# A change to a kernel

A Trainium2 kernel in raw Bass. Each change is traced through the code before it is run; then its result is given, and at the end why.

## The inputs

From the reference program:

~~~python
D_MODEL = 1024
BATCH = 1
SEQ = 512
DEPTH = 2
CONV_CH = D_MODEL // 2
CONV_WIDTH = 31
DIFF_HEADS = 4
DIFF_HEAD_DIM = (D_MODEL // 2) // DIFF_HEADS // 2
DIFF_QK = 2 * DIFF_HEADS * DIFF_HEAD_DIM
DIFF_V = DIFF_HEADS * 2 * DIFF_HEAD_DIM
ROPE_THETA = 500000.0
ROT_DIM = DIFF_HEAD_DIM // 4
GDN_HEADS = 4
GDN_HEAD_DIM = (D_MODEL // 2) // GDN_HEADS
GDN_W = GDN_HEADS * GDN_HEAD_DIM
GDN_CONV = 4
GDN_CHUNK = 64
FOX_HEADS = 4
FOX_HEAD_DIM = (D_MODEL // 2) // FOX_HEADS
FOX_W = FOX_HEADS * FOX_HEAD_DIM
Q_BLOCK = 128
D_FF = ((8 * D_MODEL + 3 * 256 - 1) // (3 * 256)) * 256
EVEN_IN = 2 * CONV_CH + 2 * DIFF_QK + DIFF_V
ODD_IN = 4 * GDN_W + 2 * GDN_HEADS + 3 * FOX_W + FOX_HEADS
MIX_W = CONV_CH + DIFF_V
kernel_name = 'hybrid_conformer_diffattn_gdn_fox'
~~~

The reference program's inputs, by name, type and shape:

~~~text
x: float32 [1, 512, 1024]
mix_norm_w: float32 [2, 1024]
ffn_norm_w: float32 [2, 1024]
final_norm_w: float32 [1024]
w_in_even: float32 [1, 1024, 2560]
conv_w: float32 [1, 31, 512]
conv_b: float32 [1, 512]
conv_ln_w: float32 [1, 512]
conv_ln_b: float32 [1, 512]
lambda_q1: float32 [1, 64]
lambda_k1: float32 [1, 64]
lambda_q2: float32 [1, 64]
lambda_k2: float32 [1, 64]
diff_subln_w: float32 [1, 128]
gdn_conv_w: float32 [1, 4, 1536]
w_in_odd: float32 [1, 1024, 3596]
gdn_a_log: float32 [1, 4]
gdn_dt_bias: float32 [1, 4]
gdn_norm_w: float32 [1, 128]
fox_forget_bias: float32 [1, 4]
w_out: float32 [2, 1024, 1024]
w_gate: float32 [2, 1024, 2816]
w_up: float32 [2, 1024, 2816]
w_down: float32 [2, 2816, 1024]
~~~

## The kernel

This version passes the check below. Parts that the changes do not touch are left out, as marked.

~~~python
import math
import numpy as np
import concourse.bass as bass
from concourse import mybir
P = 128
S = 512
D = 1024
NB = S // P
KD = D // P
FF = 2816
KF = FF // P
H = 4
TAPS, GTAPS = 31, 4
TILE = 1024
BIG = -1.0e30
T_IN0 = 0
T_OUT0 = T_IN0 + 20
T_GU0 = T_OUT0 + KD
T_DN0 = T_GU0 + 2 * KF
T_IN1 = T_DN0 + KF
T_OUT1 = T_IN1 + 29
T_GU1 = T_OUT1 + KD
# ... lines 23 to 25 left out
E_OUT0 = E_IN0 + 20
E_GU0 = E_OUT0 + KD
E_DN0 = E_GU0 + 2 * KF
E_IN1 = E_DN0 + KD
E_OUT1 = E_IN1 + 28
E_GU1 = E_OUT1 + KD
# ... lines 32 to 39 stand in the diff
V_CONVB = V_CONVW + 4 * TAPS + 4
V_LNW = V_CONVB + 4
V_LNB = V_LNW + 4
V_SUBLN = V_LNB + 4
V_GCONV = V_SUBLN + 1
V_GNORM = V_GCONV + 12 * GTAPS
# ... lines 46 to 52 stand in the diff
PAD, REP = TAPS - 1, S + 4 * TAP_STEPS - 4
LAG = 6
FILL_STEPS = 75
FOX_RATE = 1.5
NORM_EVERY = 2
LEVELS = [1, 2, 4, 8, 16, 32, 64]
def odd_tile(e):
    return T_IN1 + e + (1 if e >= HEAD_TILE else 0)
# ... lines 61 to 64 left out
HEAD_SLOTS = (("q", 0), ("q", 1))
QK_TILE_1 = T_IN0 + 5
def slot_tile(n):
    return T_IN0 + 6 + n - sum(s[0] == "c" for s in SLOTS[:n])
# ... lines 69 to 77 stand in the diff
        last = SLOTS[n - 1] if n else ("q", 1)
        after = [[], [], [], []]
        if last[0] == "q":
            after[0].append(("rope", last[1]))
        if last[0] == "g" and last[2] == 1:
            after[0].append(("gate", last[1]))
        if 3 <= n < 17:
            after[1].append(("diff_t", n - 3))
        if 2 <= n < 17:
            after[1].append(("diff_w", n - 2))
        if last[0] != "c":
            after[1].append(("lo", QK_TILE_1 + RING if not n else slot_tile(n - 1) + RING))
        if 1 <= n < 17:
            after[2].append(("diff_s", n - 1))
            after[3].append(("diff_m", n - 1))
        if n in (6, 10, 14):
            after[2].append(("diff_v", (n - 6) // 4))
# ... lines 95 to 101 left out
        for part in range(4):
# ... lines 103 to 120 left out
def fox_order():
    order = [("fox_cb", 0), ("fox_s", 0), ("fox_s", 1), ("fox_m", 0), ("fox_m", 1)]
# ... lines 123 to 134 left out
def odd_order():
# ... lines 136 to 145 left out
    order = [("l2", 0), ("tok", 6)] + first + [("tok", 7)]
# ... lines 147 to 157 left out
    norm = [("norm_sq", 0), ("norm_sum", 0), ("norm_ms", 0), ("norm_root", 0), ("norm_rec", 0), ("norm_bc", 0)] + [
# ... lines 159 to 167 left out
def shape_constants():
# ... lines 169 to 180 left out
    half = 8
# ... lines 182 to 193 left out
def build(nc, x_d, w_d, vec_d, row_d, const_d, rope_d, out_d):
# ... lines 195 to 200 left out
    def at(name, shape, dt, offset):
        t = nc.alloc_sbuf_tensor_at(name, [P] + list(shape), dt, offset=offset)
        return t, offset + (int(np.prod(shape)) * size[dt] + 31) // 32 * 32
    base = 16512
    xT, p = at("xT", [KD, S], f32, base)
    raw, p = at("raw", [RAW, TILE], f32, p)
    wring, p = at("wring", [RING, 2, TILE], f32r, p)
    at_H = p
    HH, p = at("HH", [KD, 2, S], f32r, p)
    consts, p = at("consts", [5 + len(LEVELS), P], f32, p)
# ... lines 211 to 216 stand in the diff
    at_small = p
    at_A = p = (p + 2848 + 127) // 128 * 128
    AA, p = at("AA", [KF, 2, S], f32r, p)
    gbuf, p = at("gbuf", [2, S], f32, p)
# ... lines 221 to 227 left out
    lam, q = at("lam", [8], f32, q)
# ... lines 229 to 251 left out
    q = at_M
    rope, q = at("rope", [2 * S + P], f32, q)
    ub1, q = at("ub1", [PAD + S + 2], f32, q)
    reps, q = at("reps", [GROUPS, REP], f32, q)
# ... lines 256 to 261 stand in the diff
    pbuf, q = at("pbuf", [2, 2, S], f32, q)
    wbuf, q = at("wbuf", [2, S], f32, q)
    ub0, q = at("ub0", [PAD + S + 2], f32, q)
    assert q <= at_A + 4 * 2 * S * 4
    ub = (ub0, ub1)
    cw, _ = at("cw", [4 * GROUPS * TAP_STEPS, 32], f32, at_A + 4 * 2 * S * 4)
# ... lines 268 to 271 left out
    oT, osq = qk[:, 0:H], qk[:, H:2 * H]
# ... lines 273 to 283 left out
    cin, _ = at("cin", [S + GTAPS - 1], f32, at_A)
    hrow, _ = at("hrow", [S], f32, at_z)
# ... lines 286 to 288 left out
    G5, _ = at("G5", [5, H, P], f32, at_work)
    gbufs = [[G8[:, n] for n in range(6)], [G8[:, 6], G8[:, 7]] + [G5[:, n] for n in range(4)]]
    St_b = G5[:, 4]
    gsq, _ = at("gsq", [H, S], f32, at_work)
    outT, _ = at("outT", [KD, S], f32, at_H)
# ... lines 294 to 299 left out
    PS = nc.alloc_psum_tensor("PS", [P, 8, S], f32)
    ident, cums, ones = consts[:, 0], consts[:, 1], consts[:, 2]
# ... lines 302 to 307 left out
    def blk(b):
        return slice(b * P, (b + 1) * P)
    def hd(ps_bank):
        return PS[:, ps_bank].rearrange("p (h c) -> p h c", h=H)
    def vcol(n):
        return vec[:, n:n + 1]
    def conv_bank(c):
        return 2 + SLOTS.index(("c", c)) % 2
    sems = {}
    def sem(name):
        if name not in sems:
            sems[name] = nc.alloc_semaphore(name)
# ... lines 320 to 333 stand in the diff
    down_done = sem("down_done")
    out_done = sem("out_done")
    dchain = sem("dve_chain")
    UNITS = [(h, i) for h in range(H) for i in range(NB)]
    FINAL = 4
    QK_BANK = [4, 5] + [2 + n % 2 for n, s in enumerate(SLOTS) if s[0] == "q"]
    QK_TILE = [T_IN0 + 4, T_IN0 + 5] + [slot_tile(n) for n, s in enumerate(SLOTS) if s[0] == "q"]
# ... lines 341 to 343 left out
    SUB_COLS = ((0, 12), (12, 16))
    FOX_T, FOX_V = 2, 3
    block = nc.Block()
# ... lines 347 to 361 stand in the diff
            sp.wait_ge(sem("gated"), c + 1)
            if c in (1, 2):
                sp.wait_ge(sem("conv_mm"), c)
            elif c == 3:
                sp.wait_ge(tile_used, T_OUT0)
            dst = reps3 if c == 3 else reps
# ... lines 368 to 378 stand in the diff
                replicate(REPLICATE_AFTER.index(t))
        with sp.Fori(UNROLLED // RING, N_TILES // RING) as r:
            for j in range(RING):
                behind = (j - RAW) % RING
                done = r if j < RAW else r + 1
                sp.wait_ge(hi_ready[behind], done)
                sp.wait_ge(lo_ready[behind], done)
                src = w_d[bass.ds(r * RING + j, 1)].rearrange("a p c -> (a p) c")
                sp.dma_start(raw[:, j % RAW], src).then_inc(raw_loaded[j % RAW], 16)
        for t in range(N_TILES // RING * RING, N_TILES):
# ... lines 389 to 399 stand in the diff
    def _(pool):
        def lo(t):
            pool.wait_ge(hi_ready[t % RING], slot_round(t))
            if t >= RING:
# ... lines 404 to 431 stand in the diff
            if e == HEAD_TILE - 1:
                lo(T_IN1 + HEAD_TILE + RING)
        pool.wait_ge(sem("gdn_scalars"), 1)
        nc.gpsimd.memset(St_b, 0.0).then_inc(sem("state_zero"), 1)
        for kind, a in odd_order():
            if kind == "evac":
                lo(odd_tile(a) + RING)
            if kind == "gdn":
# ... lines 440 to 443 left out
                    nc.gpsimd.tensor_tensor(vtok[:, i], vtok[:, i], per_head(beta[:, i]), ALU.mult).then_inc(gdn_pool[st], 1)
                if b == STEP_W:
                    pool.wait_ge(gdn_mm[st], j * PE_STEPS + STEP_W - 1)
# ... lines 447 to 483 stand in the diff
        def ffn(s, tg, eg, last):
            g0 = KF * s
            with act.Fori(0, KF // 2) as r:
                for c in range(2):
                    done = r * 2 + (g0 + c + 1)
                    act.wait_ge(evacuated, r * RING + (eg + 2 * c + 1))
                    nc.scalar.activation(gbuf[:, c], gbuf[:, c], ACT.Silu).then_inc(sem("gate_silu"), 1)
                    for u in range(2):
                        j = 2 * c + u
                        t = tg + RING + j
                        if u:
# ... lines 495 to 501 stand in the diff
            whole = KF // RING - (1 if last else 0)
# ... lines 503 to 517 stand in the diff
                act.wait_ge(sem("diff_max"), u + 1)
                if u >= 2 and m == 0:
                    act.wait_ge(sem("diff_w"), u - 1)
# ... lines 521 to 523 left out
        def wt_copy(u, sem_t, sem_c, dst, bank, sem_pv):
# ... lines 525 to 528 left out
            nc.scalar.activation(dst[:, h % 2, 0:i + 1, blk(i)],
                                 PS[:, bank, 0:(i + 1) * P].rearrange("p (j c) -> p j c", c=P),
                                 ACT.Copy).then_inc(sem(sem_c), 1)
        for kind, a in even_order():
            if kind == "qk" and a == (0, 0):
                act.wait_ge(sem("masks_loaded"), 16)
                nc.scalar.activation(mask16[:, 0], ident, ACT.Copy).then_inc(sem("mask16"), 1)
                nc.scalar.activation(mask16[:, 1], cmask, ACT.Copy).then_inc(sem("mask16"), 1)
# ... lines 537 to 540 left out
            elif kind == "v_evac":
                act.wait_ge(sem("lam_sum"), 1)
                nc.scalar.activation(lam[:, 4:6], PS[:, 6, 0:2], ACT.Exp).then_inc(sem("lam_exp"), 1)
            elif kind == "qk_evac":
                hi(QK_TILE[a] + RING)
            elif kind == "gate_evac":
                c, m = SLOTS[a][1:]
                hi(slot_tile(a) + RING)
                if m:
                    act.wait_ge(evacuated, slot_tile(a) + 1)
                    nc.scalar.activation(sqb[:, c % 2], sqb[:, c % 2], ACT.Sigmoid).then_inc(sem("gate_sig"), 1)
            elif kind == "conv_evac":
                act.wait_ge(sem("conv_mm"), a + 1)
                nc.scalar.activation(cacc[:, a], PS[:, conv_bank(a)], ACT.Identity, bias=vcol(V_CONVB + a)).then_inc(sem("conv_done"), 1)
# ... lines 555 to 558 left out
            elif kind == "diff_v":
                act.wait_ge(sem("diff_pv"), a + 1)
                nc.scalar.activation(oT[:, a], PS[:, DIFF_V], ACT.Copy)
                nc.scalar.activation(osq[:, a], PS[:, DIFF_V], ACT.Square).then_inc(sem("diff_osq"), 1)
            elif kind == "ln_centre":
                act.wait_ge(sem("ln_centred"), a + 1)
                nc.scalar.activation(lnsq[:, a], cacc[:, a], ACT.Square).then_inc(sem("ln_sq"), 1)
# ... lines 566 to 568 left out
            elif kind == "conv_silu":
                act.wait_ge(sem("ln_scaled"), a + 1)
                nc.scalar.activation(ytmp[:, a], cacc[:, a], ACT.Silu, bias=vcol(V_LNB + a),
                                     scale=vcol(V_LNW + a)).then_inc(sem("y_tmp"), 1)
                act.wait_ge(sem("y_tmp"), a + 1)
                nc.scalar.activation(AA[:, 4 + a, 0], ytmp[:, a], ACT.Copy).then_inc(sem("y_hi"), 1)
            elif kind == "sub_root":
                g = slice(*SUB_COLS[a])
                act.wait_ge(sem("stat_ms"), a + 1)
                nc.scalar.activation(ost[:, 0, g], ost[:, 0, g], ACT.Sqrt).then_inc(sem("stat_root"), 1)
            elif kind == "sub_hi":
                act.wait_ge(sem("y_scaled"), a + 1)
                nc.scalar.activation(AA[:, a, 0], oT[:, a], ACT.Copy).then_inc(sem("y_hi"), 1)
# ... lines 582 to 594 stand in the diff
        def tok_copy(m):
            act.wait_ge(sem("tok_t"), m + 1)
            nc.scalar.activation((ktok, vtok)[m // 4][:, :, m % 4], PS[:, 4 + m % 2].rearrange("p (b c) -> p b c", b=NB),
                                 ACT.Copy).then_inc(sem("tok_ready"), 1)
        for e in range(12):
            if e < HEAD_TILE:
                hi(odd_tile(e) + RING)
            if e == HEAD_TILE - 1:
                hi(T_IN1 + HEAD_TILE + RING)
            if e >= HEAD_TILE:
                hi(odd_tile(e) + RING)
# ... lines 606 to 616 left out
            nc.scalar.activation(dst, hbuf[:, e % 2], ACT.Silu).then_inc(sem("gsilu"), 1)
            if e < 8:
# ... lines 619 to 621 left out
                nc.scalar.activation(sqb[:, e % 2], dst, ACT.Square).then_inc(sem("gsq"), 1)
            if e == 6:
# ... lines 624 to 626 left out
                nc.scalar.activation(beta[:], baf[:, :, 0:4], ACT.Exp, scale=-1.0).then_inc(sem("gate_exp"), 1)
# ... lines 628 to 634 left out
        def gdn(i, k):
# ... lines 636 to 638 left out
            def run(pe_step, out, bank, func=ACT.Copy, **kw):
                act.wait_ge(gdn_mm[st], j * PE_STEPS + pe_step + 1)
                nc.scalar.activation(out, hd(bank), func, **kw).then_inc(gdn_act[st], 1)
# ... lines 642 to 660 left out
        def fox_exp(u):
# ... lines 662 to 665 left out
            nc.scalar.activation(fbuf[:, u % 2, 0:n], tbuf[:, u % 2, 0:n], ACT.Exp, bias=amax[:, 0, u % 2:u % 2 + 1],
                                 scale=-1.0, accum_out=asum[:, 0, u % 2:u % 2 + 1]).then_inc(sem("fox_exp"), 1)
        for kind, a in odd_order():
# ... lines 669 to 677 left out
            elif kind == "z_silu":
                act.wait_ge(evacuated, E_IN1 + 24 + a + 1)
# ... lines 680 to 684 left out
            elif kind == "fox_v":
                act.wait_ge(sem("fox_pv"), a + 1)
                nc.scalar.activation(AA[:, a, 0], PS[:, FOX_V], ACT.Copy).then_inc(sem("fox_hi"), 1)
            elif kind == "norm_sq":
# ... lines 689 to 691 left out
                for h in range(H):
                    nc.scalar.activation(gsq[:, h], qT[:, h], ACT.Square).then_inc(sem("gdn_osq"), 1)
# ... lines 694 to 696 left out
            elif kind == "norm_hi":
                act.wait_ge(sem("gy_ready"), a + 1)
                nc.scalar.activation(AA[:, 4 + a, 0], qT[:, a], ACT.Copy).then_inc(sem("y_hi"), 1)
# ... lines 700 to 712 stand in the diff
        V = nc.vector
        seq = [0]
        def link(ins):
# ... lines 716 to 733 stand in the diff
        def residual(n, e, bank):
            V.tensor_tensor(xT[:, n], xT[:, n], PS[:, bank], ALU.add).then_inc(evacuated, 1)
            dve.wait_ge(evacuated, e + 1)
        def ffn(s, tg, eg, last):
            with dve.Fori(0, KF // 2) as r:
                for c in range(2):
                    cnt = r * 2 + (KF * s + c + 1)
                    for u, buf in enumerate((gbuf, ubuf)):
                        dve.wait_ge(tile_used, r * RING + (tg + 2 * c + u + 1))
                        V.tensor_tensor(buf[:, c], PS[:, 2 * c + u], rstd[:], ALU.mult).then_inc(evacuated, 1)
                    dve.wait_ge(evacuated, r * RING + (eg + 2 * c + 2))
                    for u in range(2):
# ... lines 746 to 750 left out
                        dve.wait_ge(hi_ready[t % RING], r + slot_round(t))
                        V.tensor_tensor(wring[:, t % RING, 1], raw[:, t % RAW], wring[:, t % RING, 0].bitcast(f32),
                                        ALU.subtract).then_inc(lo_ready[t % RING], 1)
                        if u == 0:
                            dve.wait_ge(sem("ffn_hi"), cnt)
                            V.tensor_tensor(AA[:, bass.ds(r * 2 + c, 1), 1].rearrange("p a b -> p (a b)"), ubuf[:, c],
                                            AA[:, bass.ds(r * 2 + c, 1), 0].rearrange("p a b -> p (a b)").bitcast(f32),
                                            ALU.subtract).then_inc(sem("ffn_lo"), 1)
            td = tg + 2 * KF
            whole = KF // RING - (1 if last else 0)
            with dve.Fori(0, whole) as r:
                for j in range(RING):
                    t = td + RING + j
                    dve.wait_ge(hi_ready[t % RING], r + slot_round(t))
                    V.tensor_tensor(wring[:, t % RING, 1], raw[:, t % RAW], wring[:, t % RING, 0].bitcast(f32),
                                    ALU.subtract).then_inc(lo_ready[t % RING], 1)
            for t in range(td + RING + whole * RING, td + KF + (0 if last else RING - LATE)):
# ... lines 768 to 774 stand in the diff
                if n < KD - 1:
                    dve.wait_ge(down_done, (s // 2 - 1) * (KD - 1) + n + 1)
# ... lines 777 to 809 stand in the diff
            dve.wait_ge(rope_loaded, 16)
            dve.wait_ge(sem("rope_mm"), j + 1)
            dst = qk[:, j // 2 + 4 * (j % 2)]
            V.tensor_tensor(dst, hbuf[:, j % 2], rope[:, 0:S], ALU.mult)
            V.tensor_tensor(sqb[:, j % 2], PS[:, QK_BANK[j]], rope[:, S:2 * S], ALU.mult).then_inc(sem("rope_sin"), 1)
            dve.wait_ge(sem("rope_sin"), j + 1)
            V.tensor_tensor(dst, dst, sqb[:, j % 2], ALU.add).then_inc(sem("qk_ready"), 1)
        def diff_max(u):
            n = (u % NB + 1) * P
            dve.wait_ge(sem("diff_s"), u + 1)
            bank = 4 + 2 * (u % 2)
            V.tensor_reduce(amax[:, u % 2], PS[:, bank:bank + 2, 0:n], AX.X, ALU.max, negate=True).then_inc(sem("diff_max"), 1)
        def diff_combine(u):
# ... lines 823 to 825 left out
            link(V.tensor_scalar(arec[:, u % 2, 1:2], arec[:, u % 2, 1:2], lam[:, 7:8], None, ALU.mult))
# ... lines 827 to 829 left out
            V.scalar_tensor_tensor(wbuf[:, u % 2, 0:n], pbuf[:, u % 2, 1, 0:n], arec[:, u % 2, 1:2],
                                   pbuf[:, u % 2, 0, 0:n], ALU.mult, ALU.add).then_inc(sem("diff_w"), 1)
        def y_lo(k, chunk, src):
            dve.wait_ge(sem("y_hi"), k)
            V.tensor_tensor(AA[:, chunk, 1], src, AA[:, chunk, 0].bitcast(f32), ALU.subtract).then_inc(y_ready, 1)
# ... lines 835 to 840 left out
        for kind, a in even_order():
# ... lines 842 to 847 left out
            elif kind == "v_evac":
# ... lines 849 to 851 left out
                dve.wait_ge(tile_used, 4)
                for b in range(NB):
                    V.tensor_scalar(vtk[:, b], PS[:, b], rtok[:, b:b + 1], None, ALU.mult).then_inc(evacuated, 1)
            elif kind == "qk_evac":
                dve.wait_ge(tile_used, QK_TILE[a] + 1)
# ... lines 857 to 859 left out
                V.scalar_tensor_tensor(hbuf[:, a % 2], PS[:, QK_BANK[a]], 1.0 if a % 2 else SC_DIFF, rstd[:],
                                       ALU.mult, ALU.mult).then_inc(evacuated, 1)
# ... lines 862 to 865 left out
            elif kind == "gate_evac":
                c, m = SLOTS[a][1:]
                dve.wait_ge(tile_used, slot_tile(a) + 1)
# ... lines 869 to 871 left out
                V.tensor_tensor((hbuf, sqb)[m][:, c % 2], PS[:, 2 + a % 2], rstd[:], ALU.mult).then_inc(evacuated, 1)
            elif kind == "gate":
# ... lines 874 to 878 left out
                V.tensor_tensor(ub[a % 2][:, PAD:PAD + S], hbuf[:, a % 2], sqb[:, a % 2], ALU.mult).then_inc(sem("gated"), 1)
# ... lines 880 to 885 left out
            elif kind == "ln_centre":
                dve.wait_ge(sem("ln_mean_mm"), 1)
                V.scalar_tensor_tensor(cacc[:, a], PS[:, LN_MEAN], -1.0 / 512, cacc[:, a], ALU.mult, ALU.add).then_inc(sem("ln_centred"), 1)
            elif kind == "ln_var":
                dve.wait_ge(sem("ln_var_mm"), 1)
                V.tensor_scalar(lst[:, 4:8], PS[:, LN_VAR, 0:4], 1.0 / 512, 1e-5, ALU.mult, ALU.add).then_inc(sem("ln_var"), 1)
# ... lines 892 to 899 left out
            elif kind == "sub_ms":
                g = slice(*SUB_COLS[a])
                dve.wait_ge(sem("stat_mm"), a + 1)
                V.tensor_scalar(ost[:, 0, g], PS[:, SUB_STAT[a], g], 1.0 / P, 1e-6, ALU.mult, ALU.add).then_inc(sem("stat_ms"), 1)
# ... lines 904 to 948 left out
        for e in range(12):
            bank = e % 4
# ... lines 951 to 958 left out
            for k in range(1, GTAPS):
                ins = V.scalar_tensor_tensor(hbuf[:, e % 2], cin[:, k:k + S], vcol(V_GCONV + GTAPS * e + k), hbuf[:, e % 2],
# ... lines 961 to 976 left out
        def gdn(i, k):
# ... lines 978 to 983 left out
            def product(step):
                dve.wait_ge(gdn_mm[st], j * PE_STEPS + step + 1)
            if k == 0:
# ... lines 987 to 992 left out
                V.tensor_tensor(decay, hd(X), per_head(gcum[:, 0, i]), ALU.subtract).then_inc(mine, 1)
                dve.wait_ge(mine, base + 2)
                V.scalar_tensor_tensor(decay, decay, 0.0, over_heads(dmask), ALU.min, ALU.add).then_inc(mine, 1)
# ... lines 996 to 1014 left out
            elif k == STEP_S:
# ... lines 1016 to 1019 left out
                V.tensor_tensor(St_b, St_b, hd(Y), ALU.add).then_inc(mine, 1)
# ... lines 1021 to 1034 left out
        def odd_evac(e):
            dve.wait_ge(tile_used, odd_tile(e) + 1)
            if e < 20:
                dst = qd[:, e - 12] if e < 16 else kd[:, e - 16]
                V.scalar_tensor_tensor(dst, PS[:, e % 4], SC_FOX if e < 16 else 1.0, rstd[:], ALU.mult, ALU.mult).then_inc(evacuated, 1)
            elif e == 23:
                for c in range(NB):
                    V.tensor_scalar(vd[:, c], PS[:, c], rtok[:, c:c + 1], None, ALU.mult).then_inc(evacuated, 1)
            elif e >= 24:
                V.tensor_tensor(zT[:, e - 24], PS[:, e % 4], rstd[:], ALU.mult).then_inc(evacuated, 1)
        def rest(kind, a):
# ... lines 1046 to 1053 left out
            elif kind == "fox_v":
                dve.wait_ge(sem("fox_hi"), a + 1)
                V.tensor_tensor(AA[:, a, 1], PS[:, FOX_V], AA[:, a, 0].bitcast(f32), ALU.subtract).then_inc(sem("fox_y"), 1)
            elif kind == "norm_ms":
                dve.wait_ge(sem("stat_mm"), 3)
                V.tensor_scalar(ost[:, 0], PS[:, 4, 0:16], 1.0 / P, 1e-6, ALU.mult, ALU.add).then_inc(sem("stat_ms"), 1)
# ... lines 1060 to 1069 left out
        for kind, a in odd_order():
# ... lines 1071 to 1076 left out
            elif kind == "l2":
                dve.wait_ge(sem("l2_mm"), 8)
                V.tensor_scalar(l2s[:].rearrange("p a b -> p (a b)"), PS[:, 7, 0:32], 1e-6, None, ALU.add).then_inc(sem("l2_ms"), 1)
# ... lines 1080 to 1085 left out
                V.tensor_tensor(kscal[:, 2], l2s[:, :, 4:8], gexp[:, 1], ALU.mult).then_inc(sem("gdn_scalars"), 1)
            else:
                rest(kind, a)
        out_proj(3, T_OUT1, E_OUT1)
# ... lines 1090 to 1098 stand in the diff
            return nc.tensor.matmul(out, lhsT, rhs, start=start, stop=stop)
        def product(out, w, x, start, stop):
            mm(out, w[0], x[0], start, False)
            mm(out, w[0], x[1], False, False)
            return mm(out, w[1], x[0], False, stop)
        def wpair(slot, cols):
            return wring[:, slot, 0, cols], wring[:, slot, 1, cols]
        def arrived(t):
            pe.wait_ge(hi_ready[t % RING], slot_round(t))
            pe.wait_ge(lo_ready[t % RING], slot_round(t))
        def stationary(t, e, src, feed=None):
            arrived(t)
            if e >= 4:
                pe.wait_ge(evacuated, e - 3)
            for k in range(KD):
                if feed is not None:
                    pe.wait_ge(h_ready, feed + k + 1)
                last = product(PS[:, e % 4], wpair(t % RING, blk(k)), (src[:, k, 0], src[:, k, 1]), k == 0, k == KD - 1)
            last.then_inc(tile_used, 1)
        def moving(t0, j, e0):
            arrived(t0 + j)
            for m in range(2):
                k = 2 * j + m
                w = wpair((t0 + j) % RING, slice(m * S, (m + 1) * S))
                for b in range(NB):
                    if k == 0:
                        pe.wait_ge(evacuated, e0 + b - 3)
                    last = product(PS[:, (e0 + b) % 4], (HH[:, k, 0, blk(b)], HH[:, k, 1, blk(b)]), w, k == 0, k == KD - 1)
            last.then_inc(tile_used, 1)
# ... lines 1128 to 1131 left out
        def norm_stats(s, bank):
            pe.wait_ge(ssq_done, 7 * (s + 1))
            for b in range(NB):
                last = token_sum(PS[:, bank, b:b + 1], ssq[:, blk(b)])
            last.then_inc(norm_sum, 1)
        def norm_spread(s, bank):
            pe.wait_ge(norm_tok, s + 1)
            for b in range(NB):
                last = spread(PS[:, bank, blk(b)], rtok[:, b:b + 1])
            last.then_inc(norm_bc, 1)
        def diff_scores(u):
# ... lines 1143 to 1146 left out
            for m in range(2):
                bank = 4 + 2 * (u % 2) + m
                part = slice(64 * m, 64 * m + 64)
                mm(PS[:, bank, 0:n], qk[part, h, blk(i)], qk[part, 4 + h, 0:n], True, False)
            for m in range(2):
                bank = 4 + 2 * (u % 2) + m
# ... lines 1153 to 1163 left out
        def bank_free(n):
            if n < 2:
                pe.wait_ge(evacuated, 4)
                return
            before = SLOTS[n - 2]
            if before[0] == "g":
                pe.wait_ge(evacuated, slot_tile(n - 2) + 1)
# ... lines 1171 to 1174 left out
        def tile_part(t, bank, part):
            for k in (2 * part, 2 * part + 1):
                last = product(PS[:, bank], wpair(t % RING, blk(k)), (HH[:, k, 0], HH[:, k, 1]), k == 0, k == KD - 1)
            if part == 3:
# ... lines 1179 to 1198 stand in the diff
                    arrived(QK_TILE[j])
                    if j >= 2:
                        bank_free(SLOTS.index(("q", j)))
                tile_part(QK_TILE[j], QK_BANK[j], part)
            elif kind == "val_gate":
                n, part = a
                if part == 0:
                    arrived(slot_tile(n))
                    bank_free(n)
                tile_part(slot_tile(n), 2 + n % 2, part)
            elif kind == "conv":
                c, part = a
                if part == 0:
                    bank_free(SLOTS.index(("c", c)))
# ... lines 1213 to 1221 left out
            elif kind == "rope":
                pe.wait_ge(rope_loaded, 16)
                pe.wait_ge(evacuated, QK_TILE[a] + 1)
                mm(PS[:, QK_BANK[a]], rope[:, 2 * S:], hbuf[:, a % 2]).then_inc(sem("rope_mm"), 1)
# ... lines 1226 to 1285 left out
        for k in range(4, KD):
            pe.wait_ge(y_ready, k + 1)
            for n in range(RING):
                last = product(PS[:, n], wpair((T_OUT0 + n) % RING, blk((k + 4) % KD)), (AA[:, k, 0], AA[:, k, 1]), False, k == KD - 1)
                if k == KD - 1:
                    last.then_inc(tile_used, 1)
        for n in range(RING, KD):
            arrived(T_OUT0 + n)
            pe.wait_ge(evacuated, E_OUT0 + n - 3)
            for k in range(KD):
                last = product(PS[:, n % 4], wpair((T_OUT0 + n) % RING, blk((k + 4) % KD)), (AA[:, k, 0], AA[:, k, 1]), k == 0, k == KD - 1)
            last.then_inc(tile_used, 1)
        def out_proj(t0, e0, slots, ready):
            def part(n, some):
# ... lines 1300 to 1304 left out
                if k == slots[-1]:
                    last.then_inc(tile_used, 1)
            for n in range(2):
                arrived(t0 + n)
                pe.wait_ge(evacuated, e0 + n - 3)
# ... lines 1310 to 1312 left out
            for n in range(2, KD):
                arrived(t0 + n)
                pe.wait_ge(evacuated, e0 + n - 3)
                part(n, slots)
        def ffn(s, tg, eg, norm):
# ... lines 1318 to 1323 left out
            with pe.Fori(1, KF // 2) as r:
                for j in range(RING):
                    t = tg + j
                    slot = t % RING
                    pe.wait_ge(hi_ready[slot], r + slot_round(t))
                    pe.wait_ge(lo_ready[slot], r + slot_round(t))
                    pe.wait_ge(evacuated, r * RING + (eg + j - 3))
                    for k in range(KD):
                        last = product(PS[:, j], wpair(slot, blk(k)), (HH[:, k, 0], HH[:, k, 1]), k == 0, k == KD - 1)
                    last.then_inc(tile_used, 1)
            td = tg + 2 * KF
            pe.wait_ge(evacuated, eg + 2 * KF)
            for k in range(RING):
# ... lines 1337 to 1340 left out
                last.then_inc(tile_used, 1)
            with pe.Fori(1, KF // RING) as r:
                for j in range(RING):
                    t = td + j
                    pe.wait_ge(hi_ready[t % RING], r + slot_round(t))
                    pe.wait_ge(lo_ready[t % RING], r + slot_round(t))
# ... lines 1347 to 1350 left out
                    last.then_inc(tile_used, 1)
            rest = range(KF // RING * RING, KF)
            for k in rest:
                arrived(td + k)
            pe.wait_ge(sem("ffn_lo"), KF * (s + 1))
            for n in range(KD):
                for k in rest:
                    last = product(PS[:, n], wpair((td + k) % RING, blk(n)), (AA[:, k, 0], AA[:, k, 1]), False, k == KF - 1)
                    if n == KD - 1:
                        last.then_inc(tile_used, 1)
# ... lines 1361 to 1363 left out
        def tok_transpose(m):
            pe.wait_ge(sem("gsilu"), m + 5)
            if m >= 2:
                pe.wait_ge(sem("tok_ready"), m - 1)
            src = kT[:, m] if m < H else sqb[:, m % 2]
# ... lines 1369 to 1379 stand in the diff
                for k in range(KD):
                    last = product(PS[:, 6], wpair((T_IN1 + HEAD_TILE) % RING, blk(k)), (HH[:, k, 0], HH[:, k, 1]), k == 0, k == KD - 1)
                last.then_inc(tile_used, 1)
            if e == HEAD_TILE + 1:
                pe.wait_ge(small_loaded, 16)
                pe.wait_ge(sem("head_rows"), 1)
                mm(PS[:, 6, 64:76], ones[0:1, :], rowv[0:1, :])
# ... lines 1387 to 1389 left out
            if 2 <= e < 10:
                c = e - 2
                pe.wait_ge(sem("gsq"), c + 1)
                for b in range(NB):
                    last = token_sum(PS[:, 7, 8 * b + c:8 * b + c + 1], sqb[:, c % 2, blk(b)])
# ... lines 1395 to 1467 left out
        def tile_part(e, part):
# ... lines 1469 to 1471 left out
            if 20 <= e < 24:
                k = 2 * (e - 20) + part // 2
                w = wpair(t % RING, slice(k % 2 * S, (k % 2 + 1) * S))
                for b in (0, 1) if part % 2 == 0 else (2, 3):
                    if k == 0:
                        pe.wait_ge(evacuated, E_IN1 + 20 + b - 3)
# ... lines 1478 to 1492 left out
        for kind, a in odd_order():
# ... lines 1494 to 1594 left out
~~~

## The check

Each version is built for the chip and then run in the instruction-level simulator with its race detector on. The run must end, and the outputs must be finite and agree with the reference within bounds. A version can fail by a data race, a semaphore race, a deadlock, NaN or inf, wrong values, a read of memory that it has not written, or a refusal by the build. The simulator fills memory that was never written with NaN and refuses most reads of bytes that still belong to an earlier tile.

## Change 1, to the kernel above

~~~diff
--- before.py
+++ after.py
@@ -32,8 +32,8 @@
 E_DN1 = E_GU1 + 2 * KF
 HEAD_TILE = 4
 RING = 4
-HI_AFTER = (1, 3, 5, 7)
 RAW = 2
+FIRST = 4
 LATE = KF % RING
 V_NORM = 0
 V_CONVW = 40
@@ -46,7 +46,6 @@
 V_LAM = V_GNORM + 1
 V_STACK = V_LAM + 4
 N_VEC = V_STACK + 32
-OUT_DVE = 5
 GROUPS, SHIFTS, TAP_STEPS = 4, 4, 8
 REPLICATE_AFTER = (13, 19, 23, 25)
 UNROLLED = 28
@@ -69,9 +68,9 @@
 def even_order():
     order = []
     for j in range(4):
-        order += [("cw", j), ("norm", 0), ("v", j)] if j == 3 else [("v", j), ("cw", j)]
-    order.append(("v_evac", 0))
-    order += [("qk", (0, part)) for part in range(4)] + [("qk_evac", 0)]
+        order += [("v", j), ("cw", j)]
+    order += [("norm", 0), ("qk", (0, 0)), ("norm_bc", 0), ("v_evac", 0)]
+    order += [("qk", (0, part)) for part in range(1, 4)] + [("qk_evac", 0)]
     order += [("qk", (1, 0)), ("qk", (1, 1)), ("rope", 0), ("qk", (1, 2)), ("qk", (1, 3)), ("qk_evac", 1)]
     for n, slot in enumerate(SLOTS):
         kind = slot[0]
@@ -211,6 +210,7 @@
     at_work = p
     hbuf, p = at("hbuf", [2, S], f32, p)
     sqb, p = at("sqb", [2, S], f32, p)
+    squares, _ = at("squares", [4, S], f32, at_work)
     ssq, p = at("ssq", [S], f32, p)
     rstd, p = at("rstd", [S], f32, p)
     vec, p = at("vec", [N_VEC], f32, p)
@@ -256,6 +256,7 @@
     cacc, q = at("cacc", [4, S], f32, q)
     qk, q = at("qk", [8, S], f32, q)
     vtk, q = at("vtk", [NB, S], f32, q)
+    first_raw, _ = at("first_raw", [FIRST - RAW, TILE], f32, q)
     WT, q = at("WT", [2, NB, S], f32, q)
     assert q <= TOP, (q, TOP)
     q = at_A
@@ -320,14 +321,22 @@
         return sems[name]
     def slot_round(t):
         return t // RING + 1
-    x_loaded = [sem(f"x_loaded{n}") for n in range(4)]
+    def raw_count(t):
+        return 16 * (t // RAW + 1 if t < RAW else t // RAW)
+    def raw_tile(t):
+        return first_raw[:, t - RAW] if RAW <= t < FIRST else raw[:, t % RAW]
+    def raw_before(t):
+        return t - FIRST if t < FIRST + RAW else t - RAW
+    x_loaded = [sem(f"x_loaded{n}") for n in range(5)]
+    X_PART = (0, 1, 2, 2, 3, 3, 4, 4)
+    first_loaded = [sem(f"first_loaded{n}") for n in range(FIRST - RAW)]
     gdn_mm, gdn_act, gdn_dve, gdn_pool = [[sem(f"gdn{n}_{e}") for n in range(2)] for e in ("products", "act", "dve", "pool")]
     const_loaded, vec_loaded, rope_loaded, small_loaded = map(sem, ("const_loaded", "vec_loaded", "rope_loaded", "small_loaded"))
     raw_loaded = [sem(f"raw_loaded{n}") for n in range(RAW)]
     hi_ready = [sem(f"hi_ready{n}") for n in range(RING)]
     lo_ready = [sem(f"lo_ready{n}") for n in range(RING)]
     tile_used, evacuated = sem("tile_used"), sem("evacuated")
-    feed_mul, feed_hi, feed_sq, ssq_done, h_ready = map(sem, ("feed_mul", "feed_hi", "feed_sq", "ssq_done", "h_ready"))
+    feed_hi, feed_sq, ssq_done, h_ready = map(sem, ("feed_hi", "feed_sq", "ssq_done", "h_ready"))
     norm_sum, norm_ms, norm_sqrt, norm_tok, norm_bc, norm_rstd = map(
         sem, ("norm_sum", "norm_ms", "norm_sqrt", "norm_tok", "norm_bc", "norm_rstd"))
     y_ready = sem("y_ready")
@@ -347,15 +356,19 @@
     block.__enter__()
     @block.sync
     def _(sp):
-        def load_x(n):
-            sp.dma_start(xT[:, 2 * n:2 * n + 2], x_d[:, 2 * n:2 * n + 2]).then_inc(x_loaded[n], 16)
+        def load_x(part):
+            n0, n1 = X_PART.index(part), KD - X_PART[::-1].index(part)
+            sp.dma_start(xT[:, n0:n1], x_d[:, n0:n1]).then_inc(x_loaded[part], 16)
         sp.dma_start(vec[:], vec_d).then_inc(vec_loaded, 16)
         load_x(0)
         sp.dma_start(raw[:, 0], w_d[0]).then_inc(raw_loaded[0], 16)
         load_x(1)
+        load_x(2)
         sp.dma_start(raw[:, 1], w_d[1]).then_inc(raw_loaded[1], 16)
-        for n in range(2, 4):
-            load_x(n)
+        load_x(3)
+        sp.dma_start(first_raw[:, 0], w_d[2]).then_inc(first_loaded[0], 16)
+        load_x(4)
+        sp.dma_start(first_raw[:, 1], w_d[3]).then_inc(first_loaded[1], 16)
         sp.dma_start(consts[:, 0:3].rearrange("p a b -> p (a b)"), const_d[:, 0:3 * P]).then_inc(const_loaded, 16)
         sp.dma_start(rowv[0:1, :], row_d).then_inc(small_loaded, 16)
         def replicate(c):
@@ -368,11 +381,11 @@
             for sh in range(SHIFTS):
                 for g in range(GROUPS):
                     sp.dma_start(dst[32 * sh:32 * sh + 32, g], ub[c % 2][32 * g:32 * g + 32, sh:sh + REP]).then_inc(sem(f"replicated{c}"), 16)
-        for t in range(RAW, UNROLLED):
-            sp.wait_ge(hi_ready[(t - RAW) % RING], slot_round(t - RAW))
-            sp.wait_ge(lo_ready[(t - RAW) % RING], slot_round(t - RAW))
+        for t in range(FIRST, UNROLLED):
+            sp.wait_ge(hi_ready[raw_before(t) % RING], slot_round(raw_before(t)))
+            sp.wait_ge(lo_ready[raw_before(t) % RING], slot_round(raw_before(t)))
             sp.dma_start(raw[:, t % RAW], w_d[t]).then_inc(raw_loaded[t % RAW], 16)
-            if t == RING - 1:
+            if t == FIRST + RAW - 1:
                 sp.dma_start(rope[:], rope_d).then_inc(rope_loaded, 16)
                 sp.dma_start(consts[:, 3:].rearrange("p a b -> p (a b)"), const_d[:, 3 * P:]).then_inc(sem("masks_loaded"), 16)
             if t in REPLICATE_AFTER:
@@ -389,11 +402,8 @@
             sp.wait_ge(hi_ready[(t - RAW) % RING], slot_round(t - RAW))
             sp.wait_ge(lo_ready[(t - RAW) % RING], slot_round(t - RAW))
             sp.dma_start(raw[:, t % RAW], w_d[t]).then_inc(raw_loaded[t % RAW], 16)
-        for n in (0, 1, 5, 2, 3, 6, 4, 7):
-            if n < OUT_DVE:
-                sp.wait_ge(sem("out_ready"), n + 1)
-            else:
-                sp.wait_ge(sem("out_ready_pool"), n - OUT_DVE + 1)
+        for n in range(KD):
+            sp.wait_ge(sem("out_ready"), n + 1)
             sp.dma_start(out_d[:, n], outT[:, n]).then_inc(out_done, 16)
         sp.wait_ge(out_done, 16 * KD)
     @block.gpsimd
@@ -404,28 +414,10 @@
                 pool.wait_ge(tile_used, t - RING + 1)
             nc.gpsimd.tensor_tensor(wring[:, t % RING, 1], raw[:, t % RAW], wring[:, t % RING, 0].bitcast(f32),
                                     ALU.subtract).then_inc(lo_ready[t % RING], 1)
-        def add_squares(s, n):
-            if n == 0:
-                return
-            pool.wait_ge(feed_sq, KD * s + n + 1)
-            if n == 1:
-                if s:
-                    pool.wait_ge(norm_sum, s)
-                nc.gpsimd.tensor_tensor(ssq[:], sqb[:, 0], sqb[:, 1], ALU.add).then_inc(ssq_done, 1)
-            else:
-                pool.wait_ge(ssq_done, 7 * s + n - 1)
-                nc.gpsimd.tensor_tensor(ssq[:], ssq[:], sqb[:, n % 2], ALU.add).then_inc(ssq_done, 1)
-        for n in range(KD):
-            add_squares(0, n)
         for u in ub:
             nc.gpsimd.memset(u[:, 0:PAD], 0.0).then_inc(sem("pad_zero"), 1)
             nc.gpsimd.memset(u[:, PAD + S:], 0.0).then_inc(sem("pad_zero"), 1)
-        for n in range(KD):
-            if n < 4:
-                lo(T_OUT0 + RING + n)
-            add_squares(1, n)
-        for n in range(KD):
-            add_squares(2, n)
+        pool.wait_ge(evacuated, E_IN1)
         nc.gpsimd.memset(cin[:, 0:GTAPS - 1], 0.0).then_inc(sem("cin_zero"), 1)
         for e in range(12):
             lo(odd_tile(e) + RING)
@@ -447,37 +439,29 @@
                     nc.gpsimd.tensor_tensor(gbufs[st][3], ktok[:, i], per_head(kscal[:, 1, i]), ALU.mult).then_inc(gdn_pool[st], 1)
                     pool.wait_ge(gdn_pool[st], j * POOL_STEPS + 2)
                     nc.gpsimd.tensor_tensor(ktok[:, i], ktok[:, i], per_head(kscal[:, 2, i]), ALU.mult).then_inc(gdn_pool[st], 1)
-        for n in range(KD):
-            if n < 4:
-                lo(T_OUT1 + RING + n)
-            add_squares(3, n)
-        for n in range(KD):
-            add_squares(4, n)
-        for n in range(OUT_DVE, KD):
-            pool.wait_ge(evacuated, E_DN1 + n + 1)
-            nc.gpsimd.tensor_scalar(outT[:, n], xT[:, n], vcol(V_NORM + KD * FINAL + n), None, ALU.mult).then_inc(sem("out_weighted"), 1)
-        pool.wait_ge(sem("out_weighted"), KD - OUT_DVE)
-        pool.wait_ge(norm_rstd, FINAL + 1)
-        for n in range(OUT_DVE, KD):
-            nc.gpsimd.tensor_tensor(outT[:, n], outT[:, n], rstd[:], ALU.mult).then_inc(sem("out_ready_pool"), 1)
     @block.scalar
     def _(act):
         def hi(t):
-            act.wait_ge(raw_loaded[t % RAW], 16 * (t // RAW + 1))
+            if RAW <= t < FIRST:
+                act.wait_ge(first_loaded[t - RAW], 16)
+            else:
+                act.wait_ge(raw_loaded[t % RAW], raw_count(t))
             if t >= RING:
                 act.wait_ge(tile_used, t - RING + 1)
-            nc.scalar.activation(wring[:, t % RING, 0], raw[:, t % RAW], ACT.Copy).then_inc(hi_ready[t % RING], 1)
-        def feed(s, n):
-            if s < FINAL:
-                act.wait_ge(feed_mul, KD * s + n + 1)
-                nc.scalar.activation(HH[:, n, 0], hbuf[:, n % 2], ACT.Copy).then_inc(feed_hi, 1)
-            else:
-                act.wait_ge(evacuated, E_DN1 + n + 1)
-            if n >= 2:
-                act.wait_ge(ssq_done, 7 * s + max(n - 2, 1))
+            nc.scalar.activation(wring[:, t % RING, 0], raw_tile(t), ACT.Copy).then_inc(hi_ready[t % RING], 1)
+        def feed_hi_(s, n):
+            nc.scalar.activation(HH[:, n, 0], xT[:, n], ACT.Copy, scale=vcol(V_NORM + KD * s + n)).then_inc(feed_hi, 1)
+        def feed_square(s, n):
+            if n >= 4:
+                act.wait_ge(ssq_done, 7 * s + max(n - 4, 1))
             elif s:
                 act.wait_ge(ssq_done, 7 * s)
-            nc.scalar.activation(sqb[:, n % 2], xT[:, n], ACT.Square).then_inc(feed_sq, 1)
+            nc.scalar.activation(squares[:, n % 4], xT[:, n], ACT.Square).then_inc(feed_sq, 1)
+        def feed(s, n, e0):
+            act.wait_ge(evacuated, e0 + n + 1)
+            if s < FINAL:
+                feed_hi_(s, n)
+            feed_square(s, n)
         def norm_root(s):
             act.wait_ge(norm_ms, s + 1)
             nc.scalar.activation(nst[:], nst[:], ACT.Sqrt).then_inc(norm_sqrt, 1)
@@ -495,7 +479,7 @@
                             act.wait_ge(sem("ffn_mul"), done)
                             nc.scalar.activation(AA[:, bass.ds(r * 2 + c, 1), 0].rearrange("p a b -> p (a b)"),
                                                  ubuf[:, c], ACT.Copy).then_inc(sem("ffn_hi"), 1)
-                        act.wait_ge(raw_loaded[t % RAW], r * (16 * RING // RAW) + 16 * (t // RAW + 1))
+                        act.wait_ge(raw_loaded[t % RAW], r * (16 * RING // RAW) + raw_count(t))
                         act.wait_ge(tile_used, r * RING + (t - RING + 1))
                         nc.scalar.activation(wring[:, t % RING, 0], raw[:, t % RAW], ACT.Copy).then_inc(hi_ready[t % RING], 1)
             td = tg + 2 * KF
@@ -503,15 +487,24 @@
             with act.Fori(0, whole) as r:
                 for j in range(RING):
                     t = td + RING + j
-                    act.wait_ge(raw_loaded[t % RAW], r * (16 * RING // RAW) + 16 * (t // RAW + 1))
+                    act.wait_ge(raw_loaded[t % RAW], r * (16 * RING // RAW) + raw_count(t))
                     act.wait_ge(tile_used, r * RING + (t - RING + 1))
                     nc.scalar.activation(wring[:, t % RING, 0], raw[:, t % RAW], ACT.Copy).then_inc(hi_ready[t % RING], 1)
             for t in range(td + RING + whole * RING, td + KF + (0 if last else RING - LATE)):
                 hi(t)
+        act.wait_ge(vec_loaded, 16)
         for n in range(KD):
-            feed(0, n)
-            if n in HI_AFTER:
-                hi(HI_AFTER.index(n))
+            act.wait_ge(x_loaded[X_PART[n]], 16)
+            feed_hi_(0, n)
+            if n < 2:
+                act.wait_ge(raw_loaded[0], 16)
+                ins = nc.scalar.activation(wring[:, 0, 0, n * S:(n + 1) * S], raw[:, 0, n * S:(n + 1) * S], ACT.Copy)
+                ins.then_inc(hi_ready[0] if n else sem("first_hi"), 1)
+            elif n % 2 == 0:
+                hi(n // 2)
+            if n % 2:
+                feed_square(0, n - 1)
+                feed_square(0, n)
         def diff_exp(u):
             n = (u % NB + 1) * P
             for m in range(2):
@@ -582,13 +575,13 @@
         for n in range(KD):
             if n < 4:
                 hi(T_OUT0 + RING + n)
-            feed(1, n)
+            feed(1, n, E_OUT0)
             if n >= 4:
                 hi(T_OUT0 + RING + n)
         norm_root(1)
         ffn(0, T_GU0, E_GU0, False)
         for n in range(KD):
-            feed(2, n)
+            feed(2, n, E_DN0)
         for t in range(T_IN1 + RING - LATE, T_IN1 + RING):
             hi(t)
         norm_root(2)
@@ -700,13 +693,13 @@
         for n in range(KD):
             if n < 4:
                 hi(T_OUT1 + RING + n)
-            feed(3, n)
+            feed(3, n, E_OUT1)
             if n >= 4:
                 hi(T_OUT1 + RING + n)
         norm_root(3)
         ffn(1, T_GU1, E_GU1, True)
         for n in range(KD):
-            feed(4, n)
+            feed(4, n, E_DN1)
         norm_root(4)
     @block.vector
     def _(dve):
@@ -716,18 +709,28 @@
             seq[0] += 1
             ins.then_inc(dchain, 1)
             dve.wait_ge(dchain, seq[0])
-        def feed_mul_(s, n):
-            if n >= 2:
-                dve.wait_ge(h_ready, KD * s + n - 1)
-            V.tensor_scalar(hbuf[:, n % 2], xT[:, n], vcol(V_NORM + KD * s + n), None, ALU.mult).then_inc(feed_mul, 1)
         def feed_lo(s, n):
             dve.wait_ge(feed_hi, KD * s + n + 1)
-            V.tensor_tensor(HH[:, n, 1], hbuf[:, n % 2], HH[:, n, 0].bitcast(f32), ALU.subtract).then_inc(h_ready, 1)
-        def norm_finish(s, bank):
+            V.scalar_tensor_tensor(HH[:, n, 1], xT[:, n], vcol(V_NORM + KD * s + n), HH[:, n, 0].bitcast(f32),
+                                   ALU.mult, ALU.subtract).then_inc(h_ready, 1)
+        def add_square(s, n):
+            if n == 0:
+                return
+            dve.wait_ge(feed_sq, KD * s + n + 1)
+            if n == 1:
+                if s:
+                    dve.wait_ge(norm_sum, s)
+                V.tensor_tensor(ssq[:], squares[:, 0], squares[:, 1], ALU.add).then_inc(ssq_done, 1)
+            else:
+                dve.wait_ge(ssq_done, 7 * s + n - 1)
+                V.tensor_tensor(ssq[:], ssq[:], squares[:, n % 4], ALU.add).then_inc(ssq_done, 1)
+        def norm_rstd_tokens(s, bank):
             dve.wait_ge(norm_sum, s + 1)
             V.tensor_scalar(nst[:], PS[:, bank, 0:NB], 1.0 / D, 1e-6, ALU.mult, ALU.add).then_inc(norm_ms, 1)
             dve.wait_ge(norm_sqrt, s + 1)
             V.reciprocal(rtok[:], nst[:]).then_inc(norm_tok, 1)
+        def norm_finish(s, bank):
+            norm_rstd_tokens(s, bank)
             dve.wait_ge(norm_bc, s + 1)
             V.tensor_copy(rstd[:], PS[:, bank]).then_inc(norm_rstd, 1)
             dve.wait_ge(norm_rstd, s + 1)
@@ -768,7 +771,7 @@
                 lo(t)
         def lo(t):
             dve.wait_ge(hi_ready[t % RING], slot_round(t))
-            V.tensor_tensor(wring[:, t % RING, 1], raw[:, t % RAW], wring[:, t % RING, 0].bitcast(f32),
+            V.tensor_tensor(wring[:, t % RING, 1], raw_tile(t), wring[:, t % RING, 0].bitcast(f32),
                             ALU.subtract).then_inc(lo_ready[t % RING], 1)
         def down(s, td, e0):
             for n in range(KD):
@@ -777,33 +780,38 @@
                 else:
                     dve.wait_ge(tile_used, td + KF)
                 residual(n, e0 + n, n)
-                if s < FINAL:
-                    feed_mul_(s, n)
-                    if n:
+                if n:
+                    if s < FINAL:
                         feed_lo(s, n - 1)
+                    add_square(s, n - 1)
             if s < FINAL:
                 feed_lo(s, KD - 1)
+                add_square(s, KD - 1)
         def out_proj(s, t0, e0):
             for n in range(KD):
                 dve.wait_ge(tile_used, t0 + n + 1)
                 residual(n, e0 + n, (e0 + n) % 4)
-                feed_mul_(s, n)
                 if n:
                     feed_lo(s, n - 1)
-                if n >= 5:
+                    add_square(s, n - 1)
                     lo(t0 + RING + n - 1)
             feed_lo(s, KD - 1)
+            add_square(s, KD - 1)
             lo(t0 + RING + KD - 1)
         dve.wait_ge(vec_loaded, 16)
         for n in range(KD):
-            dve.wait_ge(x_loaded[n // 2], 16)
-            feed_mul_(0, n)
-            if n:
-                feed_lo(0, n - 1)
-            if n in (2, 4, 6):
-                lo(n // 2 - 1)
-        feed_lo(0, KD - 1)
-        lo(RING - 1)
+            dve.wait_ge(x_loaded[X_PART[n]], 16)
+            feed_lo(0, n)
+            if n < 2:
+                dve.wait_ge(hi_ready[0] if n else sem("first_hi"), 1)
+                half = slice(n * S, (n + 1) * S)
+                V.tensor_tensor(wring[:, 0, 1, half], raw[:, 0, half], wring[:, 0, 0, half].bitcast(f32),
+                                ALU.subtract).then_inc(lo_ready[0] if n else sem("first_lo"), 1)
+            elif n % 2 == 0:
+                lo(n // 2)
+            if n % 2:
+                add_square(0, n - 1)
+                add_square(0, n)
         V.tensor_tensor(lam[0:64, 0:1], vec[0:64, V_LAM:V_LAM + 1], vec[0:64, V_LAM + 1:V_LAM + 2], ALU.mult).then_inc(sem("lam_prod"), 1)
         V.tensor_tensor(lam[0:64, 1:2], vec[0:64, V_LAM + 2:V_LAM + 3], vec[0:64, V_LAM + 3:V_LAM + 4], ALU.mult).then_inc(sem("lam_prod"), 1)
         def rope_finish(j):
@@ -1090,9 +1098,10 @@
         norm_finish(3, 7)
         ffn(1, T_GU1, E_GU1, True)
         down(4, T_DN1, E_DN1)
-        norm_finish(4, 7)
-        for n in range(OUT_DVE):
-            V.scalar_tensor_tensor(outT[:, n], xT[:, n], vcol(V_NORM + KD * FINAL + n), rstd[:], ALU.mult, ALU.mult).then_inc(sem("out_ready"), 1)
+        norm_rstd_tokens(4, 7)
+        dve.wait_ge(norm_bc, FINAL + 1)
+        for n in range(KD):
+            V.scalar_tensor_tensor(outT[:, n], xT[:, n], vcol(V_NORM + KD * FINAL + n), PS[:, 7], ALU.mult, ALU.mult).then_inc(sem("out_ready"), 1)
     @block.tensor
     def _(pe):
         def mm(out, lhsT, rhs, start=True, stop=True):
@@ -1179,20 +1188,26 @@
                 last.then_inc(tile_used, 1)
         for kind, a in even_order():
             if kind == "v":
-                if a == 3:
-                    pe.wait_ge(const_loaded, 16)
-                    norm_stats(0, 7)
-                arrived(T_IN0 + a)
+                if a == 0:
+                    pe.wait_ge(sem("first_hi"), 1)
+                    pe.wait_ge(sem("first_lo"), 1)
+                else:
+                    arrived(T_IN0 + a)
                 for k in (2 * a, 2 * a + 1):
+                    if k == 1:
+                        arrived(T_IN0)
                     w = wpair((T_IN0 + a) % RING, slice(k % 2 * S, (k % 2 + 1) * S))
                     pe.wait_ge(h_ready, k + 1)
                     for b in range(NB):
                         last = product(PS[:, b], (HH[:, k, 0, blk(b)], HH[:, k, 1, blk(b)]), w, k == 0, k == KD - 1)
                 last.then_inc(tile_used, 1)
-                if a == 3:
-                    norm_spread(0, 7)
-                    pe.wait_ge(sem("lam_prod"), 2)
-                    mm(PS[:, 6, 0:2], ones[0:64, :], lam[0:64, 0:2]).then_inc(sem("lam_sum"), 1)
+            elif kind == "norm":
+                pe.wait_ge(const_loaded, 16)
+                norm_stats(0, 7)
+            elif kind == "norm_bc":
+                norm_spread(0, 7)
+                pe.wait_ge(sem("lam_prod"), 2)
+                mm(PS[:, 6, 0:2], ones[0:64, :], lam[0:64, 0:2]).then_inc(sem("lam_sum"), 1)
             elif kind == "qk":
                 j, part = a
                 if part == 0:
@@ -1369,11 +1384,24 @@
             for b in range(NB):
                 last = nc.tensor.transpose(PS[:, 4 + m % 2, blk(b)], src[:, blk(b)], ident)
             last.then_inc(sem("tok_t"), 1)
+        for pair in ((0, 1), (2, 3)):
+            for k in range(4):
+                for e in pair:
+                    if k == 0:
+                        arrived(T_IN1 + e)
+                        pe.wait_ge(evacuated, E_DN0 + e + 1)
+                    pe.wait_ge(h_ready, 2 * KD + k + 1)
+                    product(PS[:, e], wpair((T_IN1 + e) % RING, blk(k)), (HH[:, k, 0], HH[:, k, 1]), k == 0, False)
         for e in range(12):
-            stationary(odd_tile(e), E_IN1 + e, HH, feed=2 * KD if e == 0 else None)
+            if e < 4:
+                for k in range(4, KD):
+                    pe.wait_ge(h_ready, 2 * KD + k + 1)
+                    last = product(PS[:, e], wpair((T_IN1 + e) % RING, blk(k)), (HH[:, k, 0], HH[:, k, 1]), False, k == KD - 1)
+                last.then_inc(tile_used, 1)
+            else:
+                stationary(odd_tile(e), E_IN1 + e, HH)
             if e == 0:
                 norm_stats(2, 7)
-            if e == 1:
                 norm_spread(2, 7)
             if e == HEAD_TILE - 1:
                 arrived(T_IN1 + HEAD_TILE)
~~~

### Trace

1. Hunks in order.
- Constants: `HI_AFTER` and `OUT_DVE` go, `FIRST = 4` comes.
- `even_order`: v/cw uniform; "norm" after v 3; new kind "norm_bc" after qk part 0.
- Layout: `squares` [4,S] at `at_work`; `first_raw` [2,TILE] at the offset of `WT`.
- Helpers: `raw_count`, `raw_tile`, `raw_before`, five `x_loaded`, two `first_loaded`.
- SP: x in five parts, tiles 2 and 3 into `first_raw`, ring loads from tile 4, rope at t=5, output in order.
- Pool: squares, out-projection `lo` and final weighting go; a wait on `evacuated` comes.
- ACT: `feed_hi_` reads xT with a scale; four square slots; first tile in halves.
- DVE: `feed_lo` from xT, `add_square`, all out-projection `lo`, final output from bank 7.
- PE: first tile in halves, norm split, odd tiles 0 to 3 interleaved in banks 0 to 3.

2. Layout. `squares` is 4·512·4 = 8192 B, exactly hbuf (4096) plus sqb (4096), so it stops before ssq. `first_raw` is 8192 B inside the 16384 B of `WT`. Does `WT` get written before tiles 2 and 3 are read? WT copies follow diff scores, which follow PE work behind `arrived(T_IN0 + 3)`, which needs both hi and lo of tile 3. Closed.

3. x parts. `X_PART` gives 0:1, 1:2, 2:4, 4:6, 6:8 by `KD - X_PART[::-1].index(part)` (8-7, 8-6, 8-4, 8-2, 8-0). All eight chunks are loaded, each part on its own semaphore.

4. Raw counts. Slot 0 receives tiles 0, 4, 6, 8: `raw_count` gives 16, 32, 48, 64. Slot 1 receives 1, 5, 7: 16, 32, 48. `raw_before(4)=0`, `(5)=1`, `(6)=4`, `(27)=25`. The dynamic loop at r=7, j=0 loads tile 28 behind tile 26 in ring slot 2, whose round is 7 = r. The FFN loops add 32 per trip of four tiles, two per slot. Counts agree.

5. First tile in halves. ACT: n=0 waits raw_loaded[0], writes half 0, `first_hi`; n=1 writes half 1, hi_ready[0]. DVE mirrors with `first_lo` and lo_ready[0]. PE k=0 uses columns 0:S after `first_hi`, `first_lo`; at `if k == 1: arrived(T_IN0)` it takes the other half. Can SP refill raw slot 0 while half 0 is still read? Its waits are on the half 1 increments. The Trainium skill's PSUM page calls the ScalarE and VectorE queues strict FIFO and says an engine-attached update fires on completion. Half 0 also has its own hi/lo link. Closed.

6. Squares at s=0. ACT n=1 writes slots 0 and 1, n=3 slots 2 and 3. At n=5, square 4 waits `ssq_done` ≥ 1, which is the add of slots 0 and 1; square 5 the same. Square 6 waits 2 (slot 2 added), square 7 waits 3. DVE makes 7 increments per stage, and `norm_stats` waits 7(s+1). The DVE add at n=1 waits feed_sq 2, from ACT n=1; at n=3 it waits 4, at n=7 it waits 8. No loop.

7. Later stages. Square 0 of s=1 waits `evacuated` E_OUT0+1 and ssq_done 7. The bytes are hbuf[0], last touched by rope and gate work that feeds y and hence the out-projection, so it is behind. Stage 3 follows gdn use of G5 and gsq behind the norm and out-projection in the same way. `ssq` at n=1 waits `norm_sum` s, the last PE read of ssq.

8. `feed_hi_` reads xT: stage 0 waits x_loaded and vec_loaded, later ones the residual's increment. The ACT scale as a [P,1] fp32 operand is legal by the skill's ScalarE page. HH[n,0] is overwritten only after the residual, which PE reaches after its last HH read. `feed_lo` has xT and HH in SBUF, both from partition 0, and computes xT·w minus hi as before.

9. Out-projection `lo`. DVE trips n=1..7 do t0+4..t0+10, the tail t0+11: eight tiles, once each, replacing Pool's four. Cycle? Trip n=1: ACT does hi(t0+4) on tile_used t0+1, then feed 0 on the residual 0; DVE's feed_lo(0) and lo(t0+4) follow. Trip n=2: hi(t0+5), feed 1, feed_sq 2, add 1, lo(t0+5). PE's tile t0+4 needs lo(t0+4), done at n=1, before DVE waits for tile_used t0+5 at n=4. Trip n=5: ACT feeds 4 and then does hi(t0+8) on tile_used t0+5. SP's load of t0+8 needs lo(t0+6), from n=3. Last trip the same. No cycle.

10. Pool. `cin` lies on AA. Was the removed squares chain what held its memset back? The new `pool.wait_ge(evacuated, E_IN1)` means all down residuals are done, hence PE has read AA. Closed. The pad memsets now come at once, into buffers not yet used.

11. Even order. DVE's "norm" handler is left out; with `norm_finish(0,7)` it would wait for norm_bc, which PE posts after qk part 0 on tile 4. That tile needs lo(4), whose caller is left out as well. The order puts all "v" entries before "norm", and ACT/DVE work per "v" fits it. PE's `norm_spread` needs only norm_tok. Bank 7 holds norm and qk uses bank 4, so no collision. lam_sum follows norm_bc, ahead of ACT's v_evac.

12. Odd head. Bank e is free after residual e: the wait is E_DN0+e+1, and down puts chunk n in bank n. For k in 0..3, PE waits h_ready 2·KD+k+1; each bank starts once, at k=0, and e<4 adds k=4..7 with start False. tile_used rises four times in tile order. `norm_stats(2,7)` waits ssq_done 21, after residual 7 has read bank 7. New: PE needs tiles T_IN1+2 and +3 before the norm. ACT does their hi before `norm_root(2)`. The DVE `lo` of these two stands in left-out lines; if it followed norm_finish(2) there would be a deadlock, but nothing printed shows that.
 hi(T_IN1+3) itself waits tile_used T_IN1, the end of down. Closed on the printed part.

13. Ending. DVE waits norm_bc 5 and reads bank 7 as the only PSUM operand, with xT and vec in SBUF. No wait on norm_rstd 5 remains once Pool's is removed. outT overlays HH, whose PE reads ended before down. SP waits out_ready 1..8, and DVE gives eight.

14. Forecast: no fault was found in the printed code. The riskiest new access is `squares` over hbuf and sqb, closed by the `evacuated` and `ssq_done` waits. The residual doubt is the unseen order of `lo` against norm_finish(2), a possible deadlock only. The version should pass.

Verdict before the run: it passes the check (chance of passing: 81 in 100).

### Result

The version deadlocked.

~~~text
DeadlockException: Deadlock detected!
simulate(): machine quiescent with 48 timeline(s) still parked — deadlock:
  core 0 I-1558: parked on SemWait { wait: SyncWait { sync_type: semaphore, id: 136, ant_name: Some("norm_ms"), wait_mode: sem_ge_imm, wait_value: Some(5), wait_reg: None }, receive_overhead_ns: 8 }
  core 0 I-3062: parked on SemWait { wait: SyncWait { sync_type: semaphore, id: 135, ant_name: Some("norm_sum"), wait_mode: sem_ge_imm, wait_value: Some(5), wait_reg: None }, receive_overhead_ns: 7 }
  core 0 I-330: parked on SemWait { wait: SyncWait { sync_type: semaphore, id: 152, ant_name: Some("out_ready"), wait_mode: sem_ge_imm, wait_value: Some(1), wait_reg: None }, receive_overhead_ns: 0 }
[cut]
~~~

## Trying a fix

All three printed waits stand in the last norm: I-1558 is ACT's `norm_root(4)` waiting for `norm_ms` 5, I-3062 is DVE's `norm_rstd_tokens(4, 7)` waiting for `norm_sum` 5, and I-330 is SP waiting for `out_ready` 1. PE's line is cut; it likely waits in `norm_stats(4, 7)` for `ssq_done` 7·5 = 35. In `down`, change 1 puts `add_square(s, KD - 1)` under `if s < FINAL:`. With s = 4 the loop calls `add_square` for 0 to 6; 0 returns, so six increments follow the earlier 28 and the count ends at 34. Step 6's seven per stage fails here. A repair has to supply square 7's add, so the call leaves the branch, while `feed_lo` stays in it. `out_proj` and the stage 0 loop already add it always. Lowering PE's count instead would drop a chunk from the norm.

~~~diff
--- before.py
+++ after.py
@@ -787,5 +787,5 @@
             if s < FINAL:
                 feed_lo(s, KD - 1)
-                add_square(s, KD - 1)
+            add_square(s, KD - 1)
         def out_proj(s, t0, e0):
             for n in range(KD):
~~~

Stage 4 now gives seven adds: the last waits for `feed_sq` 40, which ACT posts after residual 7 and `ssq_done` 31, both reached. `ssq_done` gets to 35, PE can sum, and the norm chain runs to `out_ready`. Stage 2 emits the same calls as before. No bytes are added. What remains is a fault that the deadlock hid: bank 7 read directly, `outT` over `HH`, or a race or wrong value reported only later. Their printed waits look sufficient. Chance of passing: 88 in 100.

The patched version passed the check.

The run confirms the missing increment: the check passes with the call dedented, though the patched version was not run on a chip. The patch cures the fault, since the eighth square enters the sum again before the last norm. It takes back no part of the change. That PE's wait stood in `norm_stats(4, 7)` remains a guess at left-out lines, marked likely; `7 * (s + 1)` itself is printed.

## Why change 1 failed

The rule comes from the code: a wait above the total of all increments never ends. Before the change, Pool's `add_squares(4, n)` ran for every n outside any stage condition, so the last stage got its full count. A chip would hang too (not run); the Trainium skill's page on debugging hangs lists unsatisfiable semaphore waits as a cause.

The trace in hindsight. Step 6 went wrong. It states "DVE makes 7 increments per stage, and `norm_stats` waits 7(s+1)" after following stage 0 only. Step 7 then takes up the later stages without counting their `ssq_done` increments. Step 13 follows the ending from `norm_bc` 5 without asking who raises `norm_sum` to 5, and its "DVE gives eight" counts a loop that DVE never reaches.

No step ran the changed `down` with s = 4, although `if s < FINAL:` and the call `down(4, T_DN1, E_DN1)` are both printed. Inside the loop the same hunk puts only `feed_lo` under the condition and leaves `add_square` outside, a visible contrast.

The doubt kept in steps 12 and 14, `lo` of the odd head tiles against `norm_finish(2)`, is not the fault: the patched version keeps those lines unchanged and ends. The claim in step 14 that `squares` is closed by the `evacuated` and `ssq_done` waits holds: the highest `ssq_done` wait before an ACT write to it at s = 4 is 28 + 3 = 31, which even the failing version reaches. Step 14's forecast that the version should pass was false, because it rested on the count in step 6.

To carry over. When a running sum with a counted semaphore moves to another engine's loop, count its increments separately for each call, the last stage above all, and check which statements after the loop stand under a stage condition.
